# A change to a kernel

A Trainium2 kernel in raw Bass. Each change is traced through the code before it is run; then its result is given, and at the end why.

## The inputs

From the reference program:

~~~python
D_MODEL = 1024
BATCH = 1
SEQ = 512
DEPTH = 1
N_META = 16
BLOCK_Q = 128
EPS = 1e-6
NEG_INF = -1e30
SSM_WIDTH = D_MODEL // 2
SSM_GROUP = 16
SSM_GROUPS = SSM_WIDTH // SSM_GROUP
SSM_STATE = 64
DT_MIN = 1e-3
DT_MAX = 1e-1
ATT_HEADS = 4
QK_DIM = 64
V_DIM = 2 * QK_DIM
ATT_WIDTH = ATT_HEADS * V_DIM
QK_COLS = ATT_HEADS * 2 * QK_DIM
IN_COLS = SSM_WIDTH + 2 * QK_COLS + ATT_WIDTH + 2 * D_MODEL
SPLITS = (SSM_WIDTH,
          SSM_WIDTH + QK_COLS,
          SSM_WIDTH + 2 * QK_COLS,
          SSM_WIDTH + 2 * QK_COLS + ATT_WIDTH,
          SSM_WIDTH + 2 * QK_COLS + ATT_WIDTH + D_MODEL)
D_FF = ((8 * D_MODEL // 3 + 127) // 128) * 128
CONV_W = 3
DEPTH_2 = 2
CHUNK = 64
D_MIX = D_MODEL
GROUP_W = D_MIX // 4
NORM_EPS = 1e-6
MASK_VALUE = -1e30
GATE_FLOOR = 1e-20
A_KERNEL = 31
B_HEADS = 4
B_DK = GROUP_W // B_HEADS
B_DV = GROUP_W // B_HEADS
C_HEADS = 4
C_HEADDIM = GROUP_W // C_HEADS
C_GROUPS = 2
C_STATE = 128
C_CONV = 4
D_HEADS = 4
D_Q_RANK = 256
def setup_inputs(seed=0):
    out = dict(first_inputs(seed))
    for name, value in second_inputs(seed + 1).items():
        if name != "x":
            out[name + "_2"] = value
    return out
def setup_inputs(seed=0):
    import zlib
    import numpy as np
    out = dict(_drawn_inputs(seed))
    spreads = {}
    factors = {'ssm_a_re': 8.0,
     'ssm_a_im': 2.803,
     'ssm_log_dt': 2.808,
     'ssm_b_re': 3.942,
     'ssm_b_im': 3.935,
     'ssm_c_re': 3.981,
     'ssm_c_im': 3.941,
     'ssm_glu_b': 8.0,
     'q_norm_g': 4.218,
     'k_norm_g': 4.335,
     'subln_g': 3.981,
     'conv_b': 6.959,
     'post_norm_g_2': 3.042,
     'a_dw_b_2': 4.817,
     'a_ln_g_2': 8.0,
     'a_ln_b_2': 8.0,
     'a_pw_b_2': 5.95,
     'b_norm_g_2': 6.365,
     'c_norm_g_2': 3.848,
     'd_qa_g_2': 8.0,
     'd_kva_g_2': 8.0}
    for name, (base, spread) in spreads.items():
        noise = np.random.default_rng([zlib.crc32(name.encode()), seed]).standard_normal(out[name].shape)
        drawn = base * np.exp(spread * noise) if base else spread * noise
        out[name] = jnp.asarray(drawn.astype(out[name].dtype))
    for name, factor in factors.items():
        out[name] = (out[name] * factor).astype(out[name].dtype)
    return out
~~~

## The kernel

This version passes the check below. Parts that the changes do not touch are left out, as marked.

~~~python
from contextlib import ExitStack
import numpy as np
import concourse.bass as bass
from concourse import mybir
F32 = mybir.dt.float32
I32 = mybir.dt.int32
ACT = mybir.ActivationFunctionType
ALU = mybir.AluOpType
AX = mybir.AxisListType
P = 128
D = 1024
KD = D // P
NMETA = 16
SEQ = 512
# ... lines 15 to 20 left out
LAYERS = 2
NPROJ = 28
HEADS = 4
# ... lines 24 to 29 left out
TAPS = 31
# ... lines 31 to 33 left out
QKR = 96
# ... lines 35 to 54 left out
NDT = 34
# ... lines 56 to 68 left out
def numbered(keys):
    return {key: k + 1 for k, key in enumerate(keys)}
# ... lines 71 to 76 left out
READ = numbered([(i, x) for i in (0, 1) for x in (1, 2, 4, 5, 6)] + [(i, x) for i in (2, 3) for x in (1, 2, 5, 6)]
                + [(2, 4), (3, 4)] + [(i, x) for i in range(4, LAST) for x in (1, 2, 4, 5, 6) if (i, x) != EARLY] + [(LAST, x) for x in (1, 2, 5, 6, 4)])
GATES = [(i, x) for i in range(7) for x in range(7)]
GSNAP = numbered(key for key in GATES if key[1] in (0, 3))
# ... lines 81 to 96 stand in the diff
    return divmod(USE[j].index(x), 2)
def layer_loads():
    loads = []
    for j in range(NPROJ + KD):
        if j in PAIRS:
            loads += [(j, y) for y in range(4)]
        elif j - 1 not in PAIRS:
            loads.append((j, 0))
    return loads
LOADS = layer_loads()
NLOADS = len(LOADS)
LOAD_AT = {key: k for k, key in enumerate(LOADS)}
NSUMS = LAYERS * (8 * len(PAIRS) + 2)
def in_bank(l, j):
    return (j + l) % 2
# ... lines 112 to 122 left out
    def __call__(self, name, add=1):
# ... lines 124 to 127 left out
def build(nc, a, out):
    with ExitStack() as ctx:
        def sb(name, shape, dt=F32):
            return ctx.enter_context(nc.sbuf_tensor(name, shape, dt))
        SEMS = {}
# ... lines 133 to 135 left out
        PS = [ctx.enter_context(nc.psum_tensor(f"PS{p}", [P, 2, 512], F32)) for p in range(4)]
# ... lines 137 to 163 left out
        HN = sb("HN", [P, KD, T])
        R = sb("R", [P, T])
# ... lines 166 to 198 left out
        POSF = sb("POS", [P, SEQ])
        POS = POSF[:, :].bitcast(I32)
        COS = sb("COS", [P, SEQ])
# ... lines 202 to 268 left out
        PJ2 = PJ[:].rearrange("p a b -> p (a b)")[:, 0:NPROJ * SEQ].rearrange("p (a b) -> p a b", a=NPROJ)
# ... lines 270 to 273 left out
        def v2(l, name, k=0, m=1, rows=P):
            s_ = V2[name][0] + k
            return PAR2[0:rows, l, s_:s_ + m]
# ... lines 277 to 281 left out
        HP = cut(2 * 543, 2, 543)
# ... lines 283 to 288 left out
        CX = cut(1536, 3, 512)
# ... lines 290 to 299 left out
        SQD = CX
        XDTf = XDT.rearrange("p a b c -> p (a b c)")
        RD = XDTf.rearrange("p (a b) -> p a b", a=2)
# ... lines 303 to 309 left out
        KT2 = R[:, 0:SEQ]
        AC4 = R[0:NDT, 0:SEQ]
        DT4 = POSF[0:NDT, :]
# ... lines 313 to 322 left out
        CK = PJ2[:, 17, :]
        CQ = PJ2[:, 18:20, :]
        WD = PJ2[:, 17:19, :].rearrange("p a b -> p (a b)").rearrange("p (a b c) -> p a b c", a=2, b=4)
        BT = PJ2[:, 17:19, :].rearrange("p a b -> p (a b)").rearrange("p (t c) -> p t c", t=4)
        KF = PJ2[:, 24:28, :]
        rr, rt = slice(64, QKR), slice(64, P)
        HF = [slice(0, 256), slice(256, 512)]
# ... lines 330 to 341 left out
        LAYER0 = a["wst"].shape[0] - LAYERS * (NPROJ + KD)
# ... lines 343 to 350 left out
        def load_source(l, j, y):
            slot_ = a["wst"][LAYER0 + (NPROJ + KD) * l + j]
            if j not in PAIRS or USE[j][2 * y:2 * y + 2] == (0, 1):
                return slot_
            if y == 3:
                return weight_blocks(l, j)[3]
            return a["wsum"][l, PAIRS.index(j), y]
# ... lines 358 to 360 left out
        def bank(b):
            return PS[b // 2][:, b % 2, :]
        def ps(p):
            return PS[p][:].rearrange("p a b -> p (a b)")
        def halves(p, rows=P):
# ... lines 366 to 368 left out
        def two(ap):
            return ap.rearrange("p (a b) -> p a b", a=2)
        block = ctx.enter_context(nc.Block())
        @block.sync
        def _(sp):
            n = Tally("sp", sp, SEMS)
            head = 3 * P + 28
            sp.dma_start(cst[:, 0:head], a["cst"][:, 0:head]).then_inc(SEMS["ones_in"], 16)
            sp.dma_start(par1[:, :], a["par1"]).then_inc(SEMS["par_in"], 16)
            w = a["wst"]
            def load(k, src=None):
                if k >= WSLOTS:
                    sp.wait_ge(*n(f"w_free{k % WSLOTS}"))
                src = w[k] if src is None else src
                sp.dma_start(ring[:, k % WSLOTS, 0:src.shape[1]], src).then_inc(SEMS[f"w_ready{k % WSLOTS}"], 16)
# ... lines 384 to 391 left out
            load(3)
            sp.dma_start(V[:, :, :], a["s5w"]).then_inc(SEMS["s5_in"], 16)
            sp.dma_start(cst[:, head:], a["cst"][:, head:]).then_inc(SEMS["cst_in"], 16)
            sp.dma_start(POS[:, :], a["pos"]).then_inc(SEMS["pos_in"], 16)
            for k in range(WSLOTS, 36):
                load(k)
            for t in range(KD):
                sp.dma_start(X[:, t, :], a["xT"][t]).then_inc(SEMS["x_again"], 16)
            for k in range(36, LAYER0):
                load(k)
            for l in range(LAYERS):
# ... lines 403 to 415 stand in the diff
            stored = 0
            for h, q in enumerate(HE):
                for k0, k1 in EG[h]:
                    stored += 1
# ... lines 420 to 424 left out
        def _(pe):
# ... lines 426 to 617 left out
            def score(head, t):
                q0, rows = QTILES[t]
                keys = q0 + rows
# ... lines 621 to 625 left out
                if keys > 512:
                    mm(far[0], q[0], kk[0][:, 512:keys], start=True, stop=True).then_inc(SEMS["sc_far"], 1)
# ... lines 628 to 631 left out
                    mm(far[1], q[1], kk[1][:, 512:keys], start=True, stop=True).then_inc(SEMS["dve_full2"], 1)
# ... lines 633 to 852 left out
            for l in range(LAYERS):
                def part(j, lo=0, hi=KD):
                    r, b = ring_at(l, j), in_bank(l, j)
                    if lo == 0:
                        slot(r)
                        take(b)
                    for i in range(lo, hi):
                        if j == 0:
                            chunk_in(i)
                        ins = mm(bank(b), ring[:, r, i * P:i * P + P], HN[:, i, 0:SEQ], start=(i == 0), stop=(i == KD - 1))
                        if i == 0 or (i == 1 and j == 0 and l == 0):
                            freed(ins, (r - 1 - i) % WSLOTS)
                    if hi == KD:
                        ins.then_inc(SEMS[f"ba{b}"], 1)
# ... lines 867 to 869 left out
                def late(j, *products):
                    right = (HN[:, 0:4, HF[0]], HN[:, 4:8, HF[0]], SIDE[:, 1], SIDE[:, 0], HN[:, 4:8, HF[1]], SIDE[:, 2], SIDE[:, 3])
                    for x in products:
                        b = late_bank(l, j, x)
                        y, z = place_of(j, x)
                        if z == 0:
                            slot(ring_at(l, j, y))
                        if (j, x) == (PAIRS[0], 2):
                            pe.wait_ge(*n("sa_ready"))
                        take(b)
                        for k in range(4):
                            ins = mm(bank(b)[:, 0:256], pair_block(l, j, x)[:, k * P:k * P + P], right[x][:, k, :],
                                     start=(k == 0), stop=(k == 3))
                            if k == 0 and z == 0:
                                freed(ins, (ring_at(l, j, y) - 1) % WSLOTS)
                        ins.then_inc(SEMS[f"ba{b}"], 1)
                def d_sums():
                    pe.wait_ge(*n("d_tok"))
# ... lines 888 to 891 left out
                    mm(bank(2)[0:64], half_ones, SQD[:, 1, :], start=False, stop=True).then_inc(SEMS["ba2"], 1)
# ... lines 893 to 899 left out
                def d_keys(g):
                    for x in range(2):
                        take(4 + 2 * g + x)
                    for x in range(2):
                        b, hk = 4 + 2 * g + x, SWK + (2 * g + x) * 64
                        mm(bank(b)[64 * x:64 * x + 64], SW[:, hk:hk + 64], CK, start=True, stop=True).then_inc(SEMS[f"ba{b}"], 1)
# ... lines 906 to 931 left out
                def d_out():
                    pe.wait_ge(*n("d_mul"))
# ... lines 934 to 943 left out
                def b_level(i):
# ... lines 945 to 949 left out
                    for x in range(8):
                        cc, t = x // 4, x % 4
                        for kk in range(2 if near else 1):
                            keys = slice(64 * kk, 64 * kk + 64)
                            blocks = slice(kk * 32 // m, (kk + 1) * 32 // m) if near else slice(0, 1)
                            for hh in range(2):
                                rows = slice(64 * hh, 64 * hh + 64)
                                q = BQ[rows, cc, t * P:t * P + P].rearrange("p (b s m) -> p b s m", s=2, m=m)[:, blocks, 1, :]
                                o = bank(6 + hh)[keys, 64 * x:64 * x + 64].rearrange("p (b m) -> p b m", m=m)[:, blocks, :]
                                ins = mm(o, BK[rows, cc, t * P + 64 * kk:t * P + 64 * kk + 64], q, start=True, stop=True)
# ... lines 960 to 966 stand in the diff
                            t, cc = 2 * x + y // 2, y % 2
                            ins = nc.tensor.transpose(bank(6 + x)[:, y * P:y * P + P], PJ2[:, 4 + cc, t * P:t * P + P], c("ident"))
                        ins.then_inc(SEMS[f"ba{6 + x}"], 1)
# ... lines 970 to 1030 left out
                def c_decay():
                    pe.wait_ge(*n("c_mul"))
                    for h in (0, 2, 1, 3):
# ... lines 1034 to 1036 left out
                        mm(bank(2 + h), cst[rows, s0:s0 + P], AC4[rows, :], start=True, stop=True).then_inc(SEMS[f"ba{2 + h}"], 1)
# ... lines 1038 to 1091 left out
                def head(l, j, h, lo=0, hi=KD, first=False):
                    r = ring_at(l, j)
                    if lo == 0:
                        if h == 0:
                            slot(r)
                        take(in_bank(l, j))
                    for x in range(lo, hi):
                        if j == 0:
                            pe.wait_ge(*n("hn_ready"))
                        ins = mm(bank(in_bank(l, j))[:, 0:256], ring[:, r, x * P:x * P + P], HN[:, x, HF[h]], start=(x == 0), stop=(x == KD - 1))
                        if x == 0 and (j == 0) == (h == 0) and not first:
                            freed(ins, (r - 1) % WSLOTS)
                    if hi == KD:
                        ins.then_inc(SEMS[f"ba{in_bank(l, j)}"], 1)
# ... lines 1106 to 1113 left out
                if l == 0:
# ... lines 1115 to 1121 left out
                    head(l, 0, 0, first=True)
                    first_sum(1)
                    n("sq_ready", 10)
                    pe.wait_ge(SEMS["ff_u"], len(READ))
                    for j in (1, 2, 3):
# ... lines 1127 to 1148 stand in the diff
                pe.wait_ge(s, uses)
                d_score(0, 0)
                d_score(0, 1)
                for h in range(HEADS):
# ... lines 1153 to 1303 left out
        def _(act):
            n = Tally("act", act, SEMS)
            af = nc.scalar.activation
            def step(ins):
                ins.then_inc(SEMS["act_step"], 1)
                act.wait_ge(*n("act_step"))
            def mark(name):
                act.drain().then_inc(SEMS[name], 1)
            act.wait_ge(SEMS["eps_ready"], 1)
            def log_exp():
                nc.scalar.preload_act_table_set("natural_log_exp_and_others")
            def norm(src, ready, nb=2, width=H):
                log_exp()
                for k in range(KD):
                    ready(k)
                    af(HN[:, k, 0:nb * width], src[:, k, :], ACT.Square).then_inc(SEMS["sq_ready"], 1)
# ... lines 1320 to 1328 left out
            for h, q in enumerate(HX):
                for k in range(KD):
                    act.wait_ge(SEMS[f"x_in{4 * h + k // 2}"], 16)
                    af(HN[:, k, q], X[:, k, q], ACT.Square).then_inc(SEMS["sq_ready"], 1)
# ... lines 1333 to 1340 left out
            step(act.drain())
# ... lines 1342 to 1345 left out
            def evac1(name, dst):
                p = BANK[name]
                act.wait_ge(*n(f"act_full{p}"))
                if name[0] == "q":
                    af(two(PJ[:, dst, T0:T]), halves2(p), ACT.Copy).then_inc(SEMS[f"free{p}"], 1)
                else:
                    af(two(PJ[:, dst, :]), halves(p), ACT.Copy).then_inc(SEMS[f"free{p}"], 1)
            def square(dst):
                step(act.drain())
                q = slice(T0 if dst < 8 else 0, T)
                af(R[:, q], PJ[:, dst, q], ACT.Square).then_inc(SEMS["qk_sq"], 1)
            def sqroot(name, j):
# ... lines 1358 to 1362 left out
                step(act.drain())
# ... lines 1364 to 1406 left out
            for a_ in range(4):
                for r in range(2):
                    p = BANK[f"x{a_}{'ri'[r]}"]
                    act.wait_ge(*n(f"act_full{p}"))
                    af(two(XS[:, a_, r, :]), halves(p), ACT.Copy).then_inc(SEMS[f"free{p}"], 1)
# ... lines 1412 to 1449 left out
            step(act.drain())
            af(PJ[:, 0:4, T0:T], PJ[:, 0:4, T0:T], ACT.Gelu_apprx_tanh).then_inc(SEMS["ys_gelu"], 1)
            for k in range(2):
                act.wait_ge(*n(f"act_full{k}"))
                af(two(PJ[:, 12 + k, T0:T]), halves2(k), ACT.Tanh, scale=0.5).then_inc(SEMS[f"free{k}"], 1)
# ... lines 1455 to 1523 left out
            step(act.drain())
            step(af(st[:, OS:OS + 5 * HEADS], st[:, OS:OS + 5 * HEADS], ACT.Ln, bias=epsc[:, 0:1], scale=1.0 / P))
            af(st[:, OS:OS + 5 * HEADS], st[:, OS:OS + 5 * HEADS], ACT.Exp, scale=-0.5).then_inc(SEMS["o_root"], 1)
            for m in range(4):
                act.wait_ge(*n(f"act_full{m}"))
                af(two(TH[:, m, T0:T]), halves2(m), ACT.Tanh, scale=0.5, bias=glub2[:, m:m + 1]).then_inc(SEMS["glu_th"], 1)
            for h in range(HEADS):
                act.wait_ge(*n(f"act_full{h}"))
                af(PJ[:, h + 4, T0:NMETA], ps(h)[:, 0:NMETA - T0], ACT.Copy, scale=lamc[:, 6:7])
                af(PJ[:, h + 4, NMETA:T], ps(h)[:, P:P + SEQ], ACT.Copy, scale=lamc[:, 6:7]).then_inc(SEMS[f"free{h}"], 1)
# ... lines 1534 to 1536 left out
            def square(k, q):
                act.wait_ge(*n("h_ready"))
                af(HN[:, k, q], X[:, k, q], ACT.Square).then_inc(SEMS["sq_ready"], 1)
            def half_rms(h):
# ... lines 1541 to 1543 left out
                step(act.drain())
# ... lines 1545 to 1590 left out
            af(COS[:, :], COS[:, :], ACT.Sin).then_inc(SEMS["d_trig"], 1)
            kept(UP1, 0)
            kept(UP1, 3)
            def full(b):
                act.wait_ge(*n(f"ba{b}"))
            def released(ins, b):
                ins.then_inc(SEMS[f"bf{b}"], 1)
            for l in range(LAYERS):
                def evac(j, dst, func=ACT.Copy):
                    b = in_bank(l, j)
                    full(b)
                    released(af(PJ2[:, dst, :], bank(b), func, scale=1.0 if func == ACT.Copy else 0.5), b)
                def head(l, j, q, w=256):
# ... lines 1604 to 1614 stand in the diff
                    af(GT[x // 2][:, x % 2, :], bank(b), ACT.Tanh, scale=0.5)
                    released(af(PJ2[:, dst, :], bank(b), ACT.Copy), b)
                def late(j, *products):
                    d, z = LATE_DST[j], LATE_GT[j]
                    if products[0] == 0 and j in MIXED[2:]:
                        act.wait_ge(SEMS["late_added"], NADDED * l + MIXED.index(j) - 1)
                    dst = {0: z[:, 1, HF[0]], 1: PJ2[:, d, HF[0]], 2: PJ2[:, d + 1, HF[0]], 3: z[:, 0, HF[0]], 5: z[:, 0, HF[1]],
                           4: PJ2[:, d, HF[1]], 6: z[:, 1, HF[1]]}
                    for x in products:
                        b = late_bank(l, j, x)
                        full(b)
                        if x == 5:
                            af(PJ2[:, d + 1, HF[1]], bank(b)[:, 0:256], ACT.Copy, scale=-1.0)
                        released(af(dst[x], bank(b)[:, 0:256], ACT.Copy), b)
                        if x in (4, 6) or (j, x) == (26, 5):
                            mark("late_copied")
# ... lines 1631 to 1633 left out
                def late_gate(j, q=slice(0, SEQ)):
                    d = LATE_DST[j]
                    act.wait_ge(*n("late_added"))
                    step(act.drain())
                    af(GATE_GT[j][:, :, q], PJ2[:, d:d + 2, q], ACT.Tanh, scale=0.5)
                    mark("gate_th")
                def query(h):
                    x = (6, 7, 2, 3)[h]
                    full(x)
                    af(QF[0:64, h, :], bank(x)[0:64], ACT.Copy, scale=-(QKR ** -0.5)).then_inc(SEMS["d_qe"], 1)
                def key_turned():
                    act.wait_ge(*n("d_key"))
                    af(PJ2[rr, 16, :], KT2[96:128, :], ACT.Copy).then_inc(SEMS["d_key"], 1)
                def key_doubled():
                    act.wait_ge(*n("d_key", 2))
# ... lines 1649 to 1670 left out
                def c_tanh(m):
                    act.wait_ge(*n("c_dve"))
                    af(PJ2[:, 10 + m, :], CX[:, m % 3, :], ACT.Tanh).then_inc(SEMS["c_th"], 1)
                def first_square(k, q):
                    act.wait_ge(*n("x1_ready"))
                    af(HN[:, k, q], XK[:, k, q], ACT.Square).then_inc(SEMS["sq_ready"], 1)
                def first_root(q):
                    full(3)
                    released(af(R[:, q], bank(3)[:, 0:256], ACT.Ln, bias=epsc[:, 0:1], scale=1.0 / D), 3)
                    step(act.drain())
                    af(R[:, q], R[:, q], ACT.Exp, scale=-0.5).then_inc(SEMS["rms_root"], 1)
                if l == 0:
                    log_exp()
                    for k in range(6):
# ... lines 1685 to 1687 left out
                        first_square(k, slice(0, SEQ))
# ... lines 1689 to 1692 left out
                    first_root(HF[0])
                    first_square(7, HF[1])
                    first_square(6, HF[1])
                    head(l, 0, HF[0])
# ... lines 1697 to 1749 stand in the diff
                    mix(6 * h + 1)
                    d_exps(3)
                    d_turned(1)
                    mix(6 * h + 2)
                    if h == 2:
                        act.wait_ge(*n("a_dve"))
                        af(SQA[:, :, :], CA[:, :, :], ACT.Square).then_inc(SEMS["a_sq"], 1)
# ... lines 1757 to 1762 left out
                    if h == 2:
# ... lines 1764 to 1766 left out
                        step(act.drain())
                        af(RA, RA, ACT.Exp, scale=-0.5).then_inc(SEMS["a_act"], 1)
# ... lines 1769 to 1784 left out
                    if h == 2:
                        c_tanh(1)
                        act.wait_ge(*n("a_dve"))
                        af(SQA[:, :, :], CA[:, :, :], ACT.Tanh, scale=0.5).then_inc(SEMS["a_act"], 1)
# ... lines 1789 to 1819 left out
                act.wait_ge(*n("c_dve"))
                af(WCOL[:, :, :], WCOL[:, :, :], ACT.Exp).then_inc(SEMS["c_act"], 1)
                late(22, 5, 4, 6)
                act.wait_ge(*n("c_dve"))
# ... lines 1824 to 1828 left out
                af(SQB[:, :, :], ACC[:, :, :], ACT.Square).then_inc(SEMS["b_tok"], 1)
# ... lines 1830 to 1840 left out
                step(act.drain())
                af(RB[:, :, :], RB[:, :, :], ACT.Exp, scale=-0.5).then_inc(SEMS["b_act"], 1)
# ... lines 1843 to 1846 left out
                act.wait_ge(*n("c_dve"))
                af(SQC[:, :, :], YC[:, :, :], ACT.Square).then_inc(SEMS["c_tok"], 1)
# ... lines 1849 to 1856 left out
                step(act.drain())
# ... lines 1858 to 1873 left out
                def out_square(i):
                    act.wait_ge(*n("late_added"))
                    af(PJ2[:, i, :], HNY[:, i, :], ACT.Square).then_inc(SEMS["y_sq"], 1)
                    if l + 1 == LAYERS:
                        af(HNY[:, i, :], HNY[:, i, :], ACT.Copy, scale=v2(l, "post", i))
                def evac_y(i, q):
# ... lines 1880 to 1882 left out
                    af(PJ2[:, i, q], bank(b)[:, 0:w], ACT.Square).then_inc(SEMS["y_sq"], 1)
                    released(af(HNY[:, i, q], bank(b)[:, 0:w], ACT.Copy, scale=1.0 if l + 1 < LAYERS else v2(l, "post", i)), b)
                def half_root(b, q):
                    full(b)
                    released(af(R[:, q], bank(b)[:, 0:q.stop - q.start], ACT.Ln, bias=epsc[:, 0:1], scale=1.0 / D), b)
                    step(act.drain())
                    af(R[:, q], R[:, q], ACT.Exp, scale=-0.5).then_inc(SEMS["rms_root"], 1)
                def squares(k0, q):
                    for k in range(k0, k0 + 4):
                        act.wait_ge(*n("x2"))
                        af(HN[:, k, q], XK[:, k, q], ACT.Square).then_inc(SEMS["sq_ready"], 1)
# ... lines 1894 to 1928 left out
        def _(pool):
            n = Tally("pool", pool, SEMS)
            tt = nc.gpsimd.tensor_tensor
            def step(ins):
                ins.then_inc(SEMS["pool_step"], 1)
                pool.wait_ge(*n("pool_step"))
# ... lines 1935 to 1997 left out
        def _(dve):
# ... lines 1999 to 2001 left out
            def link(ins):
                ins.then_inc(SEMS["dve_step"], 1)
                dve.wait_ge(*n("dve_step"))
            def mark(name):
                dve.drain().then_inc(SEMS[name], 1)
            def post(name):
                dve.sem_inc(SEMS[name], 1)
            def join():
                link(dve.drain())
# ... lines 2011 to 2096 left out
            def pair(o0, o1, x0, x1, c0, c1, m, sign0, sign1):
                shape = [P, 16, m, 32]
                wide = lambda q: q.broadcast_to(shape)
# ... lines 2100 to 2160 left out
            def scores(h, t):
                q0, rows = QTILES[t]
                keys = q0 + rows
# ... lines 2164 to 2177 left out
            def combine(t):
                q0, rows = QTILES[t]
                keys = q0 + rows
# ... lines 2181 to 2208 left out
            def gate_out(i, x):
# ... lines 2210 to 2213 left out
                full = PS[at % 2][:, 1, 0:257]
# ... lines 2215 to 2322 left out
            def part(i, x, w=257):
                at = AT[i, x]
                dve.wait_ge(SEMS["ff_p"], DONE[i, x])
                return PS[at % 8 // 2][:, at % 2, 0:w]
# ... lines 2327 to 2331 left out
            def out_first(i):
# ... lines 2333 to 2335 left out
                stt(x0, part(i, 1), 0.5, x0, ALU.mult, ALU.add).then_inc(SEMS["ff_u"], 1)
                if i > 1:
                    mark("h_ready")
                stt(u2, part(i, 2), 0.5, s1, ALU.mult, ALU.add).then_inc(SEMS["ff_u"], 1)
                join()
            def out_over(i):
# ... lines 2342 to 2344 left out
                stt(x0, part(i, 4), 0.5, x0, ALU.mult, ALU.add).then_inc(SEMS["ff_u"], 1)
                mark("h_ready")
            def out_lower(i):
                x1, (u2, u3) = X[:, 2 * i + 1, half[0]], kept_sums(i)
                stt(u3, part(i, 5), 0.5, u2, ALU.mult, ALU.add).then_inc(SEMS["ff_u"], 1)
                join()
                link(tt(x1, x1, u3, ALU.add))
                stt(x1, part(i, 6), 0.5, x1, ALU.mult, ALU.add).then_inc(SEMS["ff_u"], 1)
# ... lines 2353 to 2425 left out
            for j in range(NFF):
# ... lines 2427 to 2435 left out
                else:
                    tt(FA[:, 0:257], s1, part(i, 1), ALU.add).then_inc(SEMS["ff_u"], 1)
                tt(u2, s1, part(i, 2), ALU.add).then_inc(SEMS["ff_u"], 1)
# ... lines 2439 to 2441 left out
                tt(FA[:, 257:514], u3, part(i, 4), ALU.add).then_inc(SEMS["ff_u"], 1)
# ... lines 2443 to 2449 left out
                tt(u3, u2, part(i, 5), ALU.add).then_inc(SEMS["ff_u"], 1)
                join()
                link(tt(BV[:, 255:512], u3, s5, ALU.add))
                tt(BV[:, 0:255], u3[:, 2:257], part(i, 6)[:, 2:257], ALU.add).then_inc(SEMS["ff_u"], 1)
# ... lines 2454 to 2477 left out
            def total(m):
# ... lines 2479 to 2483 left out
                tt(x0[:, 0:256], x0[:, 0:256], part(i, 1, 256), ALU.add).then_inc(SEMS["ff_u"], 1)
                tt(u2, s1, part(i, 2, 256), ALU.add).then_inc(SEMS["ff_u"], 1)
# ... lines 2486 to 2489 left out
                tt(x0[:, 256:512], x0[:, 256:512], part(i, 4, 256), ALU.add).then_inc(SEMS["ff_u"], 1)
                mark("x1_ready")
                tt(u3, u2, part(i, 5, 256), ALU.add).then_inc(SEMS["ff_u"], 1)
# ... lines 2493 to 2495 left out
                tt(x1[:, 0:256], x1[:, 0:256], part(i, 6, 256), ALU.add).then_inc(SEMS["ff_u"], 1)
# ... lines 2497 to 2507 left out
            def first_norm(q):
                dve.wait_ge(*n("rms_root"))
                for k in range(KD):
                    stt(HN[:, k, q], XK[:, k, q], v2(0, "pre", k), R[:, q], ALU.mult, ALU.mult).then_inc(SEMS["hn_ready"], 1)
# ... lines 2512 to 2515 left out
            tt(x0[:, HF[0]], x0[:, HF[0]], part(LAST, 1, 256), ALU.add).then_inc(SEMS["ff_u"], 1)
            mark("x1_ready")
            tt(u2, s1, part(LAST, 2, 256), ALU.add).then_inc(SEMS["ff_u"], 1)
            join()
            tt(u3, u2, part(LAST, 5, 256), ALU.add).then_inc(SEMS["ff_u"], 1)
            join()
            link(tt(x1[:, HF[0]], x1[:, HF[0]], u3, ALU.add))
            tt(x1[:, HF[0]], x1[:, HF[0]], part(LAST, 6, 256), ALU.add).then_inc(SEMS["ff_u"], 1)
# ... lines 2524 to 2532 left out
            tt(x0[:, HF[1]], x0[:, HF[1]], part(LAST, 4, 256), ALU.add).then_inc(SEMS["ff_u"], 1)
# ... lines 2534 to 2537 left out
            def released(ins, b):
                ins.then_inc(SEMS[f"bf{b}"], 1)
            for l in range(LAYERS):
                tt(LB[:, 4:6], v2(l, "lbl", 2, 2), v2(l, "lbl", 0, 2), ALU.subtract).then_inc(SEMS["b_dve"], 1)
                ts(DWH[:, :], v2(l, "dww", 0, 64), 0.5, None, ALU.mult)
# ... lines 2543 to 2560 stand in the diff
                    link(stt(QF[rt, h, :], bank(x)[rt], -(QKR ** -0.5), COS[rt, :], ALU.mult, ALU.mult))
                    post(f"bf{x}")
                    post("d_q")
                def c_prep():
                    dve.wait_ge(*n("c_act"))
                    link(stt(DT4, DT4, 0.0, AC4, ALU.max, ALU.add))
                    link(ts(LB2[0:NDT, 0:1], LB2[0:NDT, 0:1], -1.0, None, ALU.mult))
                    link(ts(AC4, DT4, LB2[0:NDT, 0:1], None, ALU.mult))
                    v.tensor_tensor_scan(AC4, c("keep", 0, SEQ, NDT), AC4, 0.0, ALU.mult, ALU.add).then_inc(SEMS["c_mul"], 1)
                def taps(cc, lo, hi):
                    for tap in range(lo, hi):
                        x, w1 = HP[:, cc, tap:tap + SEQ], DWH[:, 32 * cc + tap:32 * cc + tap + 1]
                        if tap == 0:
                            link(ts(CA[:, cc, :], x, w1, v2(l, "dwb", cc), ALU.mult, ALU.add))
                        else:
# ... lines 2576 to 2582 stand in the diff
                    released(v.tensor_tensor_reduce(SD[:, t, 0:w_], bank(2 + t % 2)[:, 0:w_], c("mlamask", SEQ - w_, w_), 1.0, 3.0e38,
                                                    ALU.add, ALU.min, sd[:, t:t + 1]), 2 + t % 2)
                    mark("d_sc")
                def weighed(h, t):
                    got(5)
                    link(v.reciprocal(sd[:, 8 + t:9 + t], sd[:, 4 + t:5 + t]))
                    released(ts(OD[:, t, h * 64:h * 64 + 64], bank(5)[:, 0:64], sd[:, 8 + t:9 + t], None, ALU.mult), 5)
                def b_prep():
                    dve.wait_ge(*n("b_act"))
                    link(ts(LB[:, 4:6], LB[:, 4:6], 0.5, 0.5, ALU.mult, ALU.add))
                    link(ts(LB[:, 0:2], LB[:, 4:6], v2(l, "isl"), None, ALU.mult))
# ... lines 2594 to 2596 left out
                    dve.wait_ge(*n("b_act"))
# ... lines 2598 to 2618 left out
                def b_next(i):
                    m = 1 << i
                    if i >= 4:
                        dve.wait_ge(*n("b_act"))
                    pairs = lambda x: x.rearrange("p a t -> p (a t)").rearrange("p (b s m) -> p b s m", s=2, m=m)
                    q, k, tot = pairs(BQ)[:, :, 1, :], pairs(BK)[:, :, 0, :], TOT[i].rearrange("p (b s) -> p b s", s=2)
                    wide = lambda s: tot[:, :, s].unsqueeze(2).broadcast_to([P, 512 // m, m])
# ... lines 2626 to 2645 left out
                def b_end():
                    dve.wait_ge(*n("b_act"))
# ... lines 2648 to 2661 left out
                def a_norm():
                    dve.wait_ge(*n("a_act"))
# ... lines 2664 to 2669 left out
                def a_act():
                    dve.wait_ge(*n("a_act"))
# ... lines 2672 to 2701 left out
                def out_add(g, x):
# ... lines 2703 to 2706 left out
                    if x == 0:
# ... lines 2708 to 2710 left out
                        tt(w[:, 0, :], w[:, 0, :], z[:, 0, HF[0]], ALU.add).then_inc(SEMS["late_added"], 1)
                    else:
                        tt(u[:, 1, :], z[:, 1, HF[1]], z[:, 0, HF[1]], ALU.subtract).then_inc(SEMS["late_added"], 1)
# ... lines 2714 to 2730 left out
                def mix_added(j):
                    late_add(j, 0)
                    join()
                    late_add(j, 1)
                    join()
# ... lines 2736 to 2763 left out
                def c_seg():
# ... lines 2765 to 2773 left out
                    tt(d16, d16, c("causal").unsqueeze(1).broadcast_to([P, 16, P]), ALU.add).then_inc(SEMS["c_dve"], 1)
# ... lines 2775 to 2811 left out
                def c_outs():
                    for g in range(2):
                        got(6 + g)
                        released(stt(YC[:, g, :], PJ2[:, 10 + g, :], v2(l, "dsk", g), bank(6 + g), ALU.mult, ALU.add), 6 + g)
                    join()
                    stt(YC[:, :, :], YC[:, :, :], 0.5, PJ2[:, 20:22, :], ALU.mult, ALU.mult).then_inc(SEMS["c_dve"], 1)
                def c_end():
                    dve.wait_ge(*n("c_act"))
                    for g in range(2):
                        ins = stt(PJ2[:, 20 + g, :], YC[:, g, :], v2(l, "cng", g), RC[:, g, :], ALU.mult, ALU.mult)
                    ins.then_inc(SEMS["y_done"], 1)
                def d_end():
                    for cc in range(2):
                        got(2 + cc)
# ... lines 2826 to 2855 stand in the diff
                b_query()
# ... lines 2857 to 2867 stand in the diff
                taps(1, 25, 28)
                weighed(1, 0)
                mix_added(12)
                b_diag()
                weighed(1, 1)
                taps(1, 28, 30)
# ... lines 2874 to 2974 left out
                def half_norm(q):
                    dve.wait_ge(*n("rms_root"))
                    for k in range(KD):
                        stt(HN[:, k, q], XK[:, k, q], v2(l + 1, "pre", k), R[:, q], ALU.mult, ALU.mult).then_inc(SEMS["hn_ready"], 1)
# ... lines 2979 to 3015 left out
def chunks(w, cols):
    w = w[:, cols]
    return w.reshape(w.shape[0] // P, P, w.shape[1]).transpose(1, 0, 2).reshape(P, -1)
# ... lines 3019 to 3029 left out
def layout(x):
# ... lines 3031 to 3034 left out
    slots = [chunks(w, s) for s in slices(0, 12)]
# ... lines 3036 to 3043 left out
    for a_, b_ in zip(slices(0, NFF), slices(NFF * P, NFF)):
        slots += [chunks(up, a_), chunks(up, b_)]
    down = f["w_down"][0].reshape(2, NFF // 2, P, 4, 2, P).transpose(3, 1, 4, 2, 0, 5).reshape(NFF // 2, 4, 2, P, 2, P)
    slots += list(down.transpose(0, 2, 3, 4, 1, 5).reshape(NFF, P, 1024))
    c0 = 7 * 256
    swap = np.r_[16:32, 0:16]
    for l in range(LAYERS):
        w2 = f["w_in_2"][l]
        two = lambda o: [chunks(w2, s) for s in slices(o, 2)]
        misc = np.zeros((D, P), np.float32)
# ... lines 3054 to 3062 stand in the diff
        for o in (c0 + 772, c0 + 1444, 6 * 256, 512):
            slots += two(o)
        wo2 = f["w_out_2"][l].reshape(4, 256, D)[[1, 3, 2, 0]].reshape(D, D)
        slots += [chunks(wo2, s) for s in slices(0, 8)]
    z["wst"] = np.stack(slots)
    s5w = np.zeros((P, 5, 16, 32), np.float32)
    for k in range(16):
        for g2 in range(2):
            st_, ch = slice(64 * g2, 64 * g2 + 64), slice(16 * g2, 16 * g2 + 16)
# ... lines 3072 to 3151 left out
~~~

## The check

Each version is built for the chip and then run in the instruction-level simulator with its race detector on. The run must end, and the outputs must be finite and agree with the reference within bounds. A version can fail by a data race, a semaphore race, a deadlock, NaN or inf, wrong values, a read of memory that it has not written, or a refusal by the build. The simulator fills memory that was never written with NaN and refuses most reads of bytes that still belong to an earlier tile.

## Change 1, to the kernel above

~~~diff
--- before.py
+++ after.py
@@ -81,16 +81,16 @@
 GREAD = numbered(key for key in GATES if key[1] not in (0, 3))
 PLACES = [3] + [2] * 18 + [2, 2, 2, 2, 1, 1]
 PLACES = [GATES[sum(PLACES[:p]):sum(PLACES[:p + 1])] for p in range(len(PLACES))]
-MIXED = (10, 12, 14, 16, 18, 20)
+MIXED = (6, 8, 10, 12, 14, 16, 18, 20)
 LATE = (22, 24, 26)
-LATE_DST = {10: 2, 12: 4, 14: 10, 16: 12, 18: 14, 20: 20, 22: 26, 24: 24, 26: 22}
+LATE_DST = {6: 8, 8: 0, 10: 2, 12: 4, 14: 10, 16: 12, 18: 14, 20: 20, 22: 26, 24: 24, 26: 22}
 PAIRS = MIXED + LATE + (NPROJ, NPROJ + 2)
 PRODUCTS = (0, 1, 2, 3, 5, 4, 6)
 USE = {j: PRODUCTS for j in PAIRS}
 USE[NPROJ] = (0, 3, 4, 5, 2, 1, 6)
 MIXES = [(j, x) for j in MIXED for x in PRODUCTS]
 MIX_PLACES = [2, 2, 1, 2, 2, 2, 2, 1, 2, 2, 2, 1] * 2
-MIX_PLACES = [MIXES[sum(MIX_PLACES[:p]):sum(MIX_PLACES[:p + 1])] for p in range(len(MIX_PLACES))]
+MIX_PLACES = [MIXES[14:][sum(MIX_PLACES[:p]):sum(MIX_PLACES[:p + 1])] for p in range(len(MIX_PLACES))]
 NADDED = len(MIXED) + 8
 OUT_ORDER = [(g, x) for g in range(2) for x in USE[NPROJ + 2 * g]]
 def place_of(j, x):
@@ -403,13 +403,13 @@
                 for k, (j, y) in enumerate(LOADS):
                     if (j, y) == (PAIRS[0], 1):
                         sp.wait_ge(SEMS["w_sums"], 16 * (NSUMS // LAYERS) * (l + 1))
-                    load(LAYER0 + NLOADS * l + k, load_source(l, j, y))
                     if (j, y) == (4, 0):
                         sp.wait_ge(SEMS["x1_ready"], 10)
                         sp.wait_ge(SEMS["x2"], 2 * KD * l)
                         for t in range(KD):
                             sp.dma_start(out[t], XK[:, t, :]).then_inc(SEMS["x_again"], 16)
-                    if (j, y) == (NPROJ, 3):
+                    load(LAYER0 + NLOADS * l + k, load_source(l, j, y))
+                    if (j, y) == (NPROJ + 2, 1):
                         sp.wait_ge(SEMS["x_again"], 16 * KD * (2 * l + 2))
                         for t in range(KD):
                             sp.dma_start(XK[:, t, :], out[t]).then_inc(SEMS["x_again"], 16)
@@ -960,7 +960,7 @@
                                 if x == 7 and kk == near:
                                     ins.then_inc(SEMS[f"bd{6 + hh}" if i < 4 else f"ba{6 + hh}"], 1)
                 def b_values():
-                    pe.wait_ge(SEMS["late_added"], NADDED * l + 2)
+                    pe.wait_ge(SEMS["late_added"], NADDED * l + MIXED.index(12) + 1)
                     for x in range(2):
                         take(6 + x)
                         for y in range(4):
@@ -1127,22 +1127,22 @@
                         head(l, j, 0)
                 for j in range(4):
                     head(l, j, 1)
+                part(4)
+                part(5, 0, 4)
                 d_sums()
-                part(4)
-                part(5)
+                part(5, 4, KD)
+                late(6, *PRODUCTS)
                 pe.wait_ge(*n("small_in", 16))
                 pe.wait_ge(*n("d_mul"))
                 d_query(0)
                 d_query(1)
-                part(6)
                 d_query(2)
                 d_query(3)
-                part(7)
+                late(8, 0, 1)
                 d_keys(0)
                 d_keys(1)
                 d_values()
-                part(8)
-                part(9)
+                late(8, 2, 3, 5, 4, 6)
                 pe.wait_ge(*n("d_tok"))
                 pe.wait_ge(*n("d_q"))
                 s, uses = n.now("bf4")
@@ -1604,11 +1604,9 @@
                     b = in_bank(l, j)
                     full(b)
                     o = bank(b)[:, 0:w]
-                    if j < 3:
-                        af(SQD[:, j, q], o, ACT.Square)
-                        released(af(PJ2[:, (18, 19, 17)[j], q], o, ACT.Copy), b)
-                    else:
-                        released(af(PJ2[:, 16, q], o, ACT.Copy), b)
+                    if j > 1:
+                        af(SQD[:, j - 2, q], o, ACT.Square)
+                    released(af(PJ2[:, (6, 7, 18, 19)[j], q], o, ACT.Copy), b)
                 def evac_gate(j, dst, x):
                     b = in_bank(l, j)
                     full(b)
@@ -1697,53 +1695,66 @@
                     first_root(HF[1])
                     for j in (1, 2, 3):
                         head(l, j, HF[0])
-                for j in range(4):
-                    head(l, j, HF[1])
-                    if j == 2:
-                        mark("d_tok")
-                mark("d_misc")
+                head(l, 0, HF[1])
+                head(l, 1, HF[1])
+                step(act.drain())
+                af(PJ2[:, 7, :], PJ2[:, 7, :], ACT.Tanh, scale=0.5)
+                mark("a_act")
+                head(l, 2, HF[1])
+                head(l, 3, HF[1])
+                log_exp()
+                full(in_bank(l, 4))
+                af(SQD[:, 2, :], bank(in_bank(l, 4)), ACT.Square)
+                released(af(PJ2[:, 17, :], bank(in_bank(l, 4)), ACT.Copy), in_bank(l, 4))
+                mark("d_tok")
                 full(2)
                 for x, width in ((0, 256), (1, P)):
                     for rows in (slice(0, 64), slice(64, 128)):
                         ins = af(RD[rows, x, :], bank(2)[64 * x:64 * x + 64], ACT.Ln, bias=epsc[rows, 0:1], scale=1.0 / width)
                 released(ins, 2)
+                evac(5, 16)
+                mark("d_misc")
+                late(6, 0)
                 step(act.drain())
                 af(RD[:, :, :], RD[:, :, :], ACT.Exp, scale=-0.5).then_inc(SEMS["d_root"], 1)
+                late(6, 1)
                 key_turned()
-                evac(4, 6)
-                evac(5, 8, ACT.Tanh)
-                mark("a_act")
                 act.wait_ge(*n("c_dve"))
                 step(af(AC4, AC4, ACT.Exp, scale=-1.0))
                 af(LB2[0:NDT, 0:1], v2(l, "alog", rows=NDT), ACT.Exp)
                 af(AC4, AC4, ACT.Ln, bias=epsc[0:NDT, 2:3]).then_inc(SEMS["c_act"], 1)
-                query(0)
-                query(1)
+                late(6, 2, 3, 5, 4, 6)
+                for h in range(HEADS):
+                    query(h)
+                act.wait_ge(SEMS["late_added"], NADDED * l + 1)
+                af(PJ2[:, 9, :], PJ2[:, 9, :], ACT.Tanh, scale=0.5)
+                mark("a_act")
                 act.wait_ge(*n("b_dve"))
                 af(LB[:, 4:6], LB[:, 4:6], ACT.Tanh, scale=0.5).then_inc(SEMS["b_act"], 1)
+                late(8, 0)
                 key_doubled()
-                evac(6, 7)
-                query(2)
-                query(3)
-                evac(7, 9, ACT.Tanh)
-                mark("a_act")
-                for g in range(2):
+                late(8, 1)
+                def keys(g):
                     for x in range(2):
                         b = 4 + 2 * g + x
                         full(b)
                         released(af(KF[0:64, 2 * g + x, :], bank(b)[64 * x:64 * x + 64], ACT.Copy), b)
+                keys(0)
+                keys(1)
                 for x in range(2):
                     full(2 + x)
                     released(af(VD[:, 2 * x:2 * x + 2, :].rearrange("p a b -> p (a b)"), bank(2 + x), ACT.Copy), 2 + x)
                 mark("d_tok")
-                evac(8, 0, ACT.Tanh)
-                evac(9, 1, ACT.Tanh)
-                mark("b_act")
+                late(8, 2, 3, 5, 4, 6)
                 d_exps(0)
                 d_exps(1)
                 for h in range(HEADS):
                     mix(6 * h)
                     d_exps(2)
+                    if h == 0:
+                        act.wait_ge(SEMS["late_added"], NADDED * l + 2)
+                        af(PJ2[:, 0:2, :], PJ2[:, 0:2, :], ACT.Tanh, scale=0.5)
+                        mark("b_act")
                     if h == 3:
                         b_rect(5)
                     d_turned(0)
@@ -2543,18 +2554,19 @@
                 ts(CWH[:, 0:24], v2(l, "ccw", 0, 24), 0.5, None, ALU.mult)
                 ts(CWH[:, 24:30], v2(l, "ccb", 0, 6), 0.5, None, ALU.mult)
                 v.memset(HP[:, :, 0:30], 0.0)
-                dve.wait_ge(*n("d_misc"))
-                link(ts(DT4, PJ2[0:NDT, 16, :], v2(l, "dtb", rows=NDT), None, ALU.add))
-                stt(AC4, DT4, -1.0, DT4, ALU.mult, ALU.max).then_inc(SEMS["c_dve"], 1)
-                tt(KT2[rt, :], PJ2[rt, 16, :], COS[rt, :], ALU.mult).then_inc(SEMS["d_key"], 1)
-                dve.wait_ge(*n("d_root"))
-                for b in range(2):
-                    stt(CQ[:, b, :], CQ[:, b, :], v2(l, "qag", b), RD[:, 0, :], ALU.mult, ALU.mult)
-                stt(CK, CK, v2(l, "kvg"), RD[:, 1, :], ALU.mult, ALU.mult).then_inc(SEMS["d_mul"], 1)
-                dve.wait_ge(*n("d_key", 2))
-                n("d_key")
-                wide = lambda x: x.unsqueeze(1).broadcast_to([QKR - 64, HEADS, SEQ])
-                tt(KF[rr, :, :], wide(KT2[rr, :]), wide(PJ2[rr, 16, :]), ALU.add).then_inc(SEMS["d_key"], 1)
+                def key_parts():
+                    dve.wait_ge(*n("d_misc"))
+                    link(ts(DT4, PJ2[0:NDT, 16, :], v2(l, "dtb", rows=NDT), None, ALU.add))
+                    stt(AC4, DT4, -1.0, DT4, ALU.mult, ALU.max).then_inc(SEMS["c_dve"], 1)
+                    tt(KT2[rt, :], PJ2[rt, 16, :], COS[rt, :], ALU.mult).then_inc(SEMS["d_key"], 1)
+                    dve.wait_ge(*n("d_root"))
+                    for b in range(2):
+                        stt(CQ[:, b, :], CQ[:, b, :], v2(l, "qag", b), RD[:, 0, :], ALU.mult, ALU.mult)
+                    stt(CK, CK, v2(l, "kvg"), RD[:, 1, :], ALU.mult, ALU.mult).then_inc(SEMS["d_mul"], 1)
+                    dve.wait_ge(*n("d_key", 2))
+                    n("d_key")
+                    wide = lambda x: x.unsqueeze(1).broadcast_to([QKR - 64, HEADS, SEQ])
+                    tt(KF[rr, :, :], wide(KT2[rr, :]), wide(PJ2[rr, 16, :]), ALU.add).then_inc(SEMS["d_key"], 1)
                 def query_turned(h):
                     x = (6, 7, 2, 3)[h]
                     dve.wait_ge(*n("d_qe"))
@@ -2576,7 +2588,7 @@
                             link(stt(CA[:, cc, :], x, w1, CA[:, cc, :], ALU.mult, ALU.add))
                 def gated(cc):
                     dve.wait_ge(*n("a_act"))
-                    link(stt(HP[:, cc, 30:542], PJ2[:, 8 + cc, :], 1.0, PJ2[:, 6 + cc, :], ALU.add, ALU.mult))
+                    link(stt(HP[:, cc, 30:542], PJ2[:, 7 + 2 * cc, :], 1.0, PJ2[:, 6 + 2 * cc, :], ALU.add, ALU.mult))
                 def scores(t):
                     w_ = t * P + P
                     got(2 + t % 2)
@@ -2826,30 +2838,30 @@
                         z = PJ2[:, 26 + cc, :]
                         released(stt(z, z, 0.5, bank(2 + cc), ALU.mult, ALU.mult), 2 + cc)
                     mark("y_done")
+                join()
                 for x in range(4):
                     side_sum(x)
                 gated(0)
-                taps(0, 0, 3)
-                query_turned(0)
-                query_turned(1)
-                taps(0, 3, 12)
-                query_turned(2)
-                taps(0, 12, 14)
-                query_turned(3)
+                taps(0, 0, 26)
+                key_parts()
                 c_prep()
-                taps(0, 14, TAPS)
+                taps(0, 26, TAPS)
+                mix_added(6)
+                for h in range(HEADS):
+                    query_turned(h)
                 gated(1)
-                taps(1, 0, 6)
+                taps(1, 0, 14)
                 scores(0)
                 scores(1)
+                mix_added(8)
                 scores(2)
-                taps(1, 6, 11)
+                taps(1, 14, 16)
                 scores(3)
                 b_prep()
                 weighed(0, 0)
-                taps(1, 11, 15)
+                taps(1, 16, 19)
                 weighed(0, 1)
-                taps(1, 15, 17)
+                taps(1, 19, 20)
                 scores(0)
                 mix_added(10)
                 weighed(0, 2)
@@ -2857,11 +2869,11 @@
                 scores(1)
                 if l == 0:
                     dve.wait_ge(SEMS["b_zero"], 1)
-                taps(1, 17, 20)
+                taps(1, 20, 22)
                 weighed(0, 3)
-                taps(1, 20, 22)
+                taps(1, 22, 24)
                 scores(2)
-                taps(1, 22, 25)
+                taps(1, 24, 25)
                 b_pick(0)
                 b_next(0)
                 scores(3)
@@ -3054,9 +3066,8 @@
         misc[:, DTROW] = w2[:, c0 + 768:c0 + 772]
         misc[:, 64:96] = w2[:, c0 + 1412:c0 + 1444]
         misc[:, 96:128] = misc[:, 64:96][:, swap]
-        slots += two(c0 + 1028) + [chunks(w2, slice(c0 + 1284, c0 + 1412)), chunks(misc, slice(0, P))]
-        for o in (0, 256, P, 256 + P):
-            slots.append(chunks(w2, slice(o, o + P)))
+        glu = [chunks(w2, slice(o, o + P)) for o in (0, 256, P, 256 + P)]
+        slots += glu[0:2] + two(c0 + 1028) + [chunks(w2, slice(c0 + 1284, c0 + 1412)), chunks(misc, slice(0, P))] + glu[2:4]
         for o in (3 * 256 + 256, 3 * 256, 3 * 256 + 512):
             slots += two(o)
         slots += [chunks(w2, s) for s in slices(c0, 6)]
~~~

### Trace

1. The diff in order:
 - Tables: `MIXED` gains 6 and 8, `LATE_DST` gains 6→8 and 8→0, and `MIX_PLACES` cuts `MIXES[14:]`. `PAIRS`, `LOADS`, `NSUMS` and `NADDED` follow.
 - sync: the `out` stores go ahead of load (4,0), and the `XK` reload moves from (28,3) to (30,1).
 - PE: `b_values` threshold; parts 4 and 5 around `d_sums`; `late(6)` and `late(8)` replace parts 6 to 9.
 - ACT: `head` destinations become PJ2 6, 7, 18, 19; `SQD[2]` and slot 17 come from j=4, slot 16 from j=5; tanh marks `a_act` and `b_act` move.
 - DVE: `key_parts` is wrapped and called later; `gated` indices change; taps are redistributed; `mix_added(6)` and `mix_added(8)` are new.
 - `layout`: weight slot order.

2. Counts. `MIXES` has 8·7=56 entries and `MIXES[14:]` starts at (10,0), with 42 entries. The list `[2,2,1,2,2,2,2,1,2,2,2,1]` sums to 21, doubled 42, in 24 places, which matches 6 per head over 4 heads. The first place is (10,0),(10,1) and the last ends at (20,6). Closed. `NADDED` goes from 14 to 16, two more additions per layer, matching the two new `mix_added` calls. `b_values` formerly waited for base+2 (10 and 12); `MIXED.index(12)+1` is now 4, covering 6, 8, 10 and 12.

3. Weights against destinations. Slots are now j=0 column 0 (value 0), j=1 column 256 (gate 0), j=2,3 c0+1028, j=4 c0+1284, j=5 misc, j=6 column P (value 1), j=7 column 256+P (gate 1). ACT places them at 6, 7, 18, 19, 17, 16, and pair 6 at 8, 9. `gated(0)` reads gate 7 and value 6; `gated(1)` reads gate 9 and value 8. CQ is 18:20 and CK is 17, misc 16. j=8,9 keep their columns and reach slots 0, 1 through pair 8. Values agree.

4. Ring frees. `part(4)` at i=0 frees j=3, and `part(5,0,4)` frees j=4. Resuming at lo=4 neither takes the bank nor frees again. `late(6)` has `place_of` pairs (0,1),(2,3),(5,4),(6): y=0 frees slot j=5, and y=1..3 free y=0..2. `late(8,0,1)` frees (6,3); the next call starts at x=2, y=1, and frees (8,0). Pair 10 frees (8,3). One free per load.

5. Does `d_sums` deadlock inside group 5? It waits `d_tok`, which ACT marks after j=4. PE finished part 4 earlier. `part(5,0,4)` takes the bank of j=3, which ACT releases before needing j=4. `d_sums` writes bank 2, while group 5 is open in bank 0 or 1, so its `has_written` bits survive. The Trainium skill's PSUM page confines the clear to one bank. ACT then takes `ba2` and later evacuates 5. No cycle.

6. SQD and its readers. `SQD[j-2]` gives 0 and 1 for the query pieces, and j=4 fills 2. `d_sums` sees rows 0 and 1 for width 256, and 2 for width 128. `mark` drains ACT, so the writes have landed.

7. The `d_root`/`d_key` chain. ACT marks `d_misc`, does `late(6,0)`, raises `d_root`, does `late(6,1)`, then waits in `key_turned`. DVE finishes 26 taps, passes `d_misc`, raises `c_dve` and `d_key`=1, passes `d_root`, raises `d_mul`, and waits `d_key`=2, which ACT supplies. DVE makes it 3 and `key_doubled` waits for 1+2=3. DVE then waits `c_act` in `c_prep`, raised by ACT before `late(6,2,...)`. PE meanwhile can stall on `take`, or on `sa_ready` at `(PAIRS[0], 2)`. Side sums are DVE's first work after a `join`, so that opens.

8. Can the queries and `late_added` cross? PE: late 6, `d_mul`, queries 0 to 3, `late(8,0,1)`. ACT: rest of late 6, four `query`, then `late_added` ≥ base+1. DVE: `mix_added(6)`, then `query_turned`. The addition needs only `late_copied`, marked at x=4 and 6 of pair 6, ahead of the queries. Then tanh of slot 9, `a_act`, and `gated(1)`: its n is the second mark. The tanh follows the DVE writes by `late_added`, and PJ2[8] is joined. Closed.

9. Keys. Banks 6 and 7 are retaken after DVE posts `bf6`, `bf7`. PE issues `late(8,0,1)`, keys, values, then the rest; ACT consumes in the same order: `late(8,0)`, `key_doubled`, `late(8,1)`, keys, values, rest. Banks 2 and 3 for values await DVE's posts, which come before `gated(1)`. No cycle.

10. `b_act`. `b_prep` consumes the LB mark; a second wait stands at 2597, possibly inside `b_prep` too. Would that hang? ACT needs `mix(0)`, `d_exps(2)` and `late_added` ≥ base+2. DVE executes `mix_added(8)` then `scores(2)` before `b_prep`, so all are available. `mix(0)` for pair 10 waits `16l+2-1`, again pair 6's addition, guarding alternating gate buffers. DVE reads the tanh of slots 0 and 1 only after the matching mark, by the printed waits.

11. Sync queue. In layer 0 the stores wait `x1_ready` ≥10, from feed-forward work needing only loads below LAYER0. In layer 1 they wait `x2` ≥16, made by layer 0. Load (4,0) behind them feeds neither. The reload waits 16·8·(2l+2): 256 in layer 0 (first loads plus stores), then 512. Moving it later cannot bring its write nearer the old readers, and nothing printed before (30,1) needs reloaded XK. `w_sums` is now required at (6,1) with 8·13+2=106 per layer; the producer loop is left out, as is the `wsum` shape.

12. Earlier writes. Layer 0's `head(0,0,HF[0])` writes PJ2[6] instead of 18, and layer 1's first halves land on 6 and 7, which held output squares. For the latter, PE's sums over those squares precede the root, `x2`, the new norm, `hn_ready` and the head product, so the read is over. Would any other tenant of slot 6 remain in layer 0? The kept sums' home is left out. HP and CA are written while RD and SQD are live; `HP = cut(...)` and `CX = cut(...)` are separate calls, and RD is on XDT. CA's address is left out. SQD overlapping HP is not shown.

13. Tables such as `LATE_GT`, `late_bank` and the Tally skips for `late_added` are left out; nothing printed fixes them at six pairs.

14. The printed lines close counts, values, bank order and every new wait. The riskiest new access is the slot 9 tanh followed by `gated(1)`, closed by `late_added` ≥ NADDED·l+1 and the `a_act` mark. Residual doubt lies in aliasing behind the earlier CA, HP and slot 6 writes, where a failure would be a race. The forecast is a pass.

Verdict before the run: it passes the check (chance of passing: 70 in 100).

### Result

The version passed the check. It also gave the right result on a Trainium2 chip.

## Why change 1 passed

A near version failed with a data race:

~~~text
RaceCondition: Single-core race (core 0)
READ(HN) without proper synchronization with prior op WRITE(HN) which is DVE instruction #958, but this READ is only synchronized with DVE instructions through #957.
Prior Instruction I-10846 : DVE TensorScalarPtr wait:S[rms_root]>=6 out=[dt.float32@HN_set+256:[[4224, 128], [1, 256]]] in=[dt.float32@X_set+272:[[4224, 128], [1, 256]], dt.float32@V_set+2048:[[2560, 128], [1, 1]], dt.float32@R_set+256:[[528, 128], [1, 256]]] op0=AluOpType.mult reverse0=False op1=AluOpType.mult reverse1=False apply_transpose=False is_tensor_scalar_addr=False is_scalar_tensor_tensor=True is_tensor_tensor_scan=False negate_second_output=False  update:S[hn_ready]++1
[cut]
~~~

From that version to this one (the hunks that bear on the fault; 6 others are left out):

~~~diff
--- before.py
+++ after.py
@@ -2838,4 +2839,5 @@
                         released(stt(z, z, 0.5, bank(2 + cc), ALU.mult, ALU.mult), 2 + cc)
                     mark("y_done")
+                join()
                 for x in range(4):
                     side_sum(x)
~~~

The place most easily broken is the start of the DVE stream in each layer. DVE writes HN with `stt(HN[:, k, q], ...)`, in `first_norm(q)` for layer 0 and in `half_norm(q)` for layer 1. After the setup ops comes `side_sum(x)`, whose body is not printed but likely reads HN.

In the kernel before the change the removed inline block stood between them. Its `link(ts(DT4, PJ2[0:NDT, 16, :], ...))` raised `dve_step` and waited for it after the HN writes. The change moves that block into `key_parts`, called after `taps(0, 0, 26)`. The setup ops left in front, such as `ts(DWH...)` and `v.memset(HP...)`, have no printed link.

The added `join()`, which is `link(dve.drain())`, restores the wait before the four side sums.

In the hunk shown, that line is all that the near version lacks. Its message names DVE #958, I-10846, writing HN from element 256 (`HF[1]`, k = 0), and a READ of HN synchronized only through #957. The reading instruction is cut; `side_sum` is likely.

The rule comes from the message and from the Trainium skill's VectorE page: queue order and the automatic DRAIN do not make a same-engine read-after-write safe, while a semaphore does. The six other hunks between the two versions are not printed and are given as not bearing on the fault.

The trace in hindsight. The forecast was right, but the deciding place was barely touched. Step 7 says only "Side sums are DVE's first work after a `join`", using it against a deadlock and not for the HN read. Step 1's DVE list omits the added `join()`.

Step 14 is false: "The riskiest new access is the slot 9 tanh". The near run puts it at the HN read, closed by `join()`.

The recounted numbers hold: 56, 42, 21, 24 places, 14 to 16, 4, 106, 256, 512.

Steps 10, 12 and 13 rested on left-out lines: those around the second `b_act` wait, the HP, CA and slot 6 tenants, `LATE_GT` and `late_bank`. The pass settles these doubts for the checker. The correct chip result supports it without proving every schedule.

To carry over. When a block containing a DVE `link` or semaphore wait is moved later, list the DVE writes before its old place and the DVE reads that now precede it, and find the completion wait that still separates them.
